# A change to a kernel

A Trainium2 kernel in raw Bass. Each change is traced through the code before it is run; then its result is given, and at the end why.

## The inputs

From the reference program:

~~~python
D_MODEL = 2048
BATCH = 1
SEQ = 256
DEPTH = 1
CTX_LEN = 256
GRID_W = 64
N_DIR = 2
D_MIX = D_MODEL
SSD_WIDTH = D_MIX // 2
GDN_WIDTH = D_MIX - SSD_WIDTH
SSD_HEAD_DIM = 64
SSD_HEADS = SSD_WIDTH // SSD_HEAD_DIM
SSD_GROUPS = 2
SSD_HEADS_PER_GROUP = SSD_HEADS // SSD_GROUPS
SSD_STATE = 128
SSD_CONV_DIM = SSD_WIDTH + 2 * SSD_GROUPS * SSD_STATE
GDN_HEAD_DIM = 128
GDN_HEADS = GDN_WIDTH // GDN_HEAD_DIM
GDN_CONV_DIM = 3 * GDN_WIDTH
CONV_K = 5
CHUNK = 128
EPS = 1e-6
OFF_XBC = D_MIX
OFF_DT = OFF_XBC + SSD_CONV_DIM
OFF_QKV = OFF_DT + N_DIR * SSD_HEADS
OFF_BETA = OFF_QKV + GDN_CONV_DIM
OFF_ALPHA = OFF_BETA + N_DIR * GDN_HEADS
IN_DIM = OFF_ALPHA + N_DIR * GDN_HEADS
DEPTH_2 = 2
ATTN_WIDTH = D_MODEL // 2
CONV_WIDTH = D_MODEL - ATTN_WIDTH
N_HEADS = 8
HEAD_DV = ATTN_WIDTH // N_HEADS
HEAD_DK = HEAD_DV // 2
N_CONV_GROUPS = 8
CONV_K_2 = 3
D_FF = 4 * D_MODEL
NUM_BUCKETS = 32
MAX_DISTANCE = 128
MAX_EXACT = NUM_BUCKETS // 2
Q_BLOCK = 128
NEG = -1e30
def setup_inputs(seed=0):
    out = dict(first_inputs(seed))
    for name, value in second_inputs(seed + 1).items():
        if name != "x":
            out[name + "_2"] = value
    return out
def setup_inputs(seed=0):
    import zlib
    import numpy as np
    out = dict(_drawn_inputs(seed))
    spreads = {}
    factors = {'conv_ssd_b': 4.064,
     'ssd_d': 2.739,
     'gdn_norm_w': 3.864,
     'q_norm_g_2': 7.083,
     'k_norm_g_2': 5.802,
     'lambda_q1_2': 2.673,
     'subln_g_2': 4.763}
    for name, (base, spread) in spreads.items():
        noise = np.random.default_rng([zlib.crc32(name.encode()), seed]).standard_normal(out[name].shape)
        drawn = base * np.exp(spread * noise) if base else spread * noise
        out[name] = jnp.asarray(drawn.astype(out[name].dtype))
    for name, factor in factors.items():
        out[name] = (out[name] * factor).astype(out[name].dtype)
    return out
~~~

## The kernel

This version passes the check below. Parts that the changes do not touch are left out, as marked.

~~~python
import math
import numpy as np
import concourse.bass as bass
from concourse import mybir
from contextlib import ExitStack
F32 = mybir.dt.float32
F32R = mybir.dt.float32r
ACT = mybir.ActivationFunctionType
ALU = mybir.AluOpType
AX = mybir.AxisListType
ds = bass.ds
P = 128
D = 2048
KT = D // P
L = 256
T = 512
C = T // P
ROW = 64
HG = 8
# ... lines 20 to 24 left out
LEVELS = 7
PACKED = 5
B32 = 32
# ... lines 28 to 35 left out
U_SMALL = 48 - N_GATE
U_GDN = U_SMALL + 1
U_BC = U_GDN + 4 * HG
U_SSD = U_BC + 4
# ... lines 40 to 45 left out
RAW = 4
# ... lines 47 to 52 left out
NATIVE = tuple(n for n in range(U_SMALL) if n % 4 == 2)
SPLIT = [n for n in range(U_SMALL + SPL) if n not in NATIVE]
# ... lines 55 to 57 left out
N_CONST = KEEP + (6 + 2 * LEVELS) * P
# ... lines 59 to 61 left out
                  ("conv_gdn", 24 * TAPS), ("sign", 1), ("dt_bias", 1), ("a_log", 1), ("mul", 1), ("skip", TS),
                  ("ssd_norm", TS), ("gdn_norm", 1), ("attn_norm", LAYERS * KT), ("mlp_norm", LAYERS * KT),
                  ("conv2", LAYERS * HEADS * 3), ("qg", LAYERS), ("kg", LAYERS), ("subln", LAYERS),
                  ("lam", LAYERS * 4 * DK)):
    PAR[_name] = (_at, _w)
    _at += _w
# ... lines 68 to 75 stand in the diff
MLP_ORDER = (("up", 0), ("up", 1), ("down", 0), ("up", 2), ("down", 1), ("up", 3), ("down", 2), ("down", 3))
ORDER = (("up", 0), ("up", 1), ("down", 0), ("up", 2), ("down", 1), ("up", 3), ("down", 2), ("down", 3))
KINDS_G = ("raw", "cum", "beta", "kb", "end", "dec")
KINDS_S = ("raw", "cum", "dt", "dte", "dec")
ORDER = ((2, 3, 0, 1), (3, 2, 1, 0))
def constants():
    i, j = np.arange(P)[:, None], np.arange(P)[None, :]
    out = np.zeros((P, N_CONST), np.float32)
    def put(name, k, a):
        at = CONST[name] + k * P
        out[:, at:at + P] = a
# ... lines 87 to 92 left out
    for d in range(2):
        le = i <= j if d == 0 else i >= j
        lt = j < i if d == 0 else j > i
        put("tri", d, le)
        put("pos", d, np.where(lt, 0.0, BIG))
# ... lines 98 to 113 stand in the diff
    n = np.maximum(dist, 0)
    exact = BUCKETS // 2
    nf = np.maximum(n, exact).astype(np.float32)
    ratio = np.log(nf / np.float32(exact)) / np.float32(math.log(128 / exact))
    large = exact + (ratio * np.float32(BUCKETS - exact)).astype(np.int32)
    bucket = np.where(n < exact, n, np.minimum(large, BUCKETS - 1))
    bucket = np.where(dist < 0, BUCKETS, bucket)
    return (np.arange(BUCKETS + 1)[:, None] == bucket[None, :]).astype(np.float32)
def ada_group(g):
    return g // 2 + (4 if g % 2 == 0 else 0)
def stream_row(n):
    if not isinstance(n, int):
        return n + N_GATE
    if U_BC <= n < U_SSD:
        return U_BC + BC_ORDER[n - U_BC] + N_GATE
# ... lines 129 to 131 left out
class Unit:
    def __init__(self, c, i=0, groups=1):
        self.c, self.i, self.groups = c, i, groups
        self.n = c + i * (4 * groups)
        self.raw = c % RAW
        self.turn = c // RAW + i * groups
        self.bank = c % 2
        early = c < U_SMALL + SPL and c in SPLIT
        order = SPLIT.index(c) if early else c - len(NATIVE)
        self.slot = order % SPL
        self.split = self.n - (c - order) + 1
# ... lines 143 to 146 left out
    def ahead(self, k):
        return Unit(self.c + k, self.i, self.groups)
class Chain:
# ... lines 150 to 152 left out
        self.before, self.per = self.base + self.n, per
        self.base, self.n = i * per + (self.before - start * per), 0
    def end(self, turns):
        assert self.n == self.per, f"{self.n} counted instructions in a turn, not {self.per}"
        self.base, self.n = self.before + turns * self.per, 0
    def add(self, instruction):
        instruction.then_inc(self.sem, 1)
        self.n += 1
        return self.base + self.n
    def wait(self, at=None):
        self.eng.wait_ge(self.sem, self.base + self.n if at is None else at)
    def link(self, instruction):
        self.add(instruction)
        self.wait()
def build(nc, stream, x_dram, const_dram, bucket_dram, par_dram, rel_dram, out_dram, scratch):
    ctx = ExitStack()
    with ctx:
# ... lines 170 to 173 left out
        def put(name, cols, dt=F32, at=None):
            if at is None:
                at = top["at"]
                top["at"] = at + 4 * cols
            assert at + 4 * cols <= 4 * 53200, (name, at + 4 * cols - 4 * 53200)
            assert at % 32 == 0, (name, at)
            return nc.alloc_sbuf_tensor_at(name, [P, cols], dt, offset=ARENA0 + at)
# ... lines 181 to 225 left out
        g_L = put("g_L", 8 * P)
        g_M = [put(f"g_M{j}", 8 * P) for j in range(2)]
        g_X = put("g_X", 8 * P)
        g_X32, g_U32, g_T32 = (g_X[:, k * 8 * B32:(k + 1) * 8 * B32] for k in range(3))
        g_U = put("g_U", 8 * P)
        g_T = put("g_T", 8 * P)
# ... lines 232 to 255 left out
        turned = put("turned", KT * L, at=shared)
        h_lo = put("h_lo", KT * L, F32R)
        mo = put("mo", KT * L, at=shared + 4 * KT * L)
        bias = put("bias", 2 * HEADS * L, at=4 * (RAW * D + 2 * SPL * D + SKEW + KT * L))
# ... lines 260 to 262 left out
        gate_raw = [put(f"gate_raw{k}", D, at=4 * (RAW * D + 2 * SPL * D + SKEW + KT * T + KT * L + k * D)) for k in range(2)]
# ... lines 264 to 280 left out
        psum = [ctx.enter_context(nc.psum_tensor(f"bank{k}", [P, 512], F32)) for k in range(8)]
        def K(name, k=0, w=P):
            at = CONST[name] + k * P
            return keep[:, at:at + w] if at < KEEP else masks[:, at - KEEP:at - KEEP + w]
# ... lines 285 to 287 left out
        IDENT, ONES = K("ident"), K("ones")
        EPS_C, QS_C, ONE_C, ZERO_C = (cols[:, k:k + 1] for k in range(4))
        raw_ready = [sem(f"raw_ready{r}") for r in range(RAW)]
        ld_x = [sem(f"ld_x{r}") for r in range(4)]
        gate_in = [sem(f"gate_in{r}") for r in range(2)]
        hi_ready, lo_ready, unit_done = sem("hi_ready"), sem("lo_ready"), sem("unit_done")
        names = """ld_par ld_masks ld_rel cols_set c_silu c_ready sq0 sq0_used x_sq x_sq_used ss1 rs1_ready coef_set shift_set
# ... lines 295 to 301 stand in the diff
            rel_mm rel_copy rel_out x_loaded ss_mm rs_ready h_hi_ready h_ready2 lam_e lam_d qk_f32 qk_sq rs_qk
            qk_ready qk_ss score_mm v_ready vt_mm vt_ready sc_ready p_exp p_ready pt_mm pt_ready
            av_mm av_sq av_ss av_rs attn_f32 attn_hi conv_f32 conv_hi yt_ready sx_upd relu_ready sq_relu hi_relu
            mlp_ready x_final out_done rel_set bias_ready dve_own act_own pool_own""".split()
        S = {n: sem(n) for n in names}
        def split_act(act, u):
            act.wait_ge(raw_ready[u.raw], (u.turn + 1) * 16)
            if u.frees is not None:
                act.wait_ge(unit_done, u.frees)
            act.copy(w_hi[u.slot][:], raw[u.raw][:]).then_inc(hi_ready, 1)
        def split_dve(dve, u):
            dve.wait_ge(hi_ready, u.split)
            dve.tensor_tensor(w_lo[u.slot][:], raw[u.raw][:], w_hi[u.slot][:], ALU.subtract).then_inc(lo_ready, 1)
        def unit_mm(pe, u, hi, lo, n, comes=None, order=None, part=(0, KT)):
            if part[0] == 0:
                pe.wait_ge(lo_ready, u.split)
# ... lines 318 to 336 left out
        def d3(ap, n):
            return ap.rearrange("p (a b) -> p a b", b=n)
        def rows4(ap):
            return ap.rearrange("p (r w) -> p r w", w=ROW + 2)[:, :, 0:ROW]
        def half_blocks(ap, level, d, which):
            w = 1 << level
            k = (d == 0) == (which == "new")
            return ap.rearrange("p (m two w) -> p m two w", two=2, w=w)[:, :, int(k)]
        def bc(ap2, n):
            return ap2.unsqueeze(2).broadcast_to([P, ap2.shape[1], n])
        def over(ap2, n):
            return ap2.unsqueeze(1).broadcast_to([P, n, ap2.shape[1]])
        block = ctx.enter_context(nc.Block())
        def tiles(eng, g, per, body, own=None):
            if g == 0:
# ... lines 352 to 356 left out
                if own:
                    own.end(2)
# ... lines 359 to 361 left out
        def pairs(eng, head, per=0, own=None):
# ... lines 363 to 369 left out
            if own:
                own.end(HEADS // 2 - 1)
        @block.sync
        def _(sp):
            def load(n, r):
                at = stream_row(n)
                sp.dma_start(raw[r][:], stream[ds(at, 1) if not isinstance(at, int) else slice(at, at + 1)]
                             .rearrange("a p m -> p (a m)")).then_inc(raw_ready[r], 16)
            def free(n):
                if n in NATIVE:
                    sp.wait_ge(unit_done, n + 1)
                else:
                    sp.wait_ge(lo_ready, Unit(n).split)
            for n in range(RAW):
                load(n, n)
            for r in range(4):
                sp.dma_start(d3(xr[:, r * 4 * T:(r + 1) * 4 * T], T),
                             x_dram[r * 512:(r + 1) * 512, :].rearrange("(k p) t -> p k t", p=P)).then_inc(ld_x[r], 16)
            for n in range(RAW, U_SMALL + RAW):
                free(n - RAW)
                load(n, n % RAW)
# ... lines 391 to 401 stand in the diff
                            sp.dma_start(d3(x_res[:], L), x_dram[:, 0:L].rearrange("(k p) t -> p k t", p=P)).then_inc(S["x_loaded"], 16)
                        if n == U_LAYER + 7:
                            sp.wait_ge(S["flip_read"], 8)
                            sp.dma_start(scratch[1], bias[:]).then_inc(S["rel_out"], 16)
            for n in range(N_SEQ // RAW * RAW, N_SEQ):
                sp.wait_ge(lo_ready, n - RAW + 1 - len(NATIVE))
                load(n, n % RAW)
            for q in range(4):
                sp.wait_ge(S["x_final"], 4 * (q + 1))
                sp.dma_start(out_dram[q * 512:(q + 1) * 512, :].rearrange("(k p) t -> p k t", p=P),
                             d3(x_res[:, q * 4 * L:(q + 1) * 4 * L], L)).then_inc(S["out_done"], 16)
            sp.wait_ge(S["out_done"], 64)
            sp.wait_ge(S["rel_out"], 32)
        @block.gpsimd
        def _(pool):
# ... lines 417 to 431 left out
            with pool.Fori(0, HG) as i:
                pool.wait_ge(S["tok_used"], i + 1)
# ... lines 434 to 445 left out
            pool.dma_start(d3(turned[:], L), bass.AP(scratch[0].tensor, 0, [[1, P], [DIST, 2 * HEADS], [1, L]])
# ... lines 447 to 450 left out
            own.link(pool.memset(n_acc[:], 0.0))
# ... lines 452 to 482 left out
        def _(pe):
            mm = pe.matmul
            def each(bank, pairs, w=P, at=0):
                for n, (lhs, rhs) in enumerate(pairs):
                    last = mm(psum[bank][:, at + n * w:at + (n + 1) * w], lhs, rhs, start=True, stop=True)
                return last
# ... lines 489 to 492 left out
            def blocks(buf, d, n=4):
                return [buf[:, (d * n + c) * P:(d * n + c + 1) * P] for c in range(n)]
# ... lines 495 to 497 left out
            mm(psum[5][0:16, 0:DIST], relb[0:BUCKETS + 1, :], onehot[0:BUCKETS + 1, :], start=True, stop=True).then_inc(S["rel_mm"], 1)
            def squares():
                pe.wait_ge(S["sq0_used"], KT)
                mm(psum[4][:], ONES, rs1[:], start=True, stop=True).then_inc(S["ss1"], 1)
# ... lines 502 to 517 left out
            def halves(u, out, q):
                for w, ready in ((w_hi, hi_ready), (w_lo, lo_ready)):
                    pe.wait_ge(ready, u.split)
                    for k in range(4):
                        m = mm(out[0:4, :], c4[:, (q * 4 + k) * 4:(q * 4 + k) * 4 + 4], w[u.slot][:, k * 512:(k + 1) * 512],
                               start=(q + k == 0 and w is w_hi), stop=(q * 4 + k == 15 and w is w_lo))
                m.then_inc(unit_done, 1)
            for g in range(2 * PAIRS):
                for q in range(4):
                    u = Unit(4 * g + q)
                    (native if u.n in NATIVE else halves)(u, psum[6 + g % 2], q)
                    if u.n == RAW + 1:
# ... lines 530 to 533 left out
            def first_unit(j, k0=0, k1=KT):
                unit_mm(pe, Unit(U_GDN + j), u_hi3, u_lo3, T if j in (1, 2) else L, part=(k0, k1))
# ... lines 536 to 539 left out
            turn(2, [sm_e[:, c * P:(c + 1) * P] for c in range(C)]).then_inc(S["sm_turned"], 1)
# ... lines 541 to 543 left out
            log = d3(tm[:], P)[:, :, 0:48]
            for d in range(2):
                mm(d3(psum[3][:, d * 192:d * 192 + 192], 48), K("tri", d), log, start=True, stop=True)
            mm(d3(psum[4][:, 0:192], 48), ONES, log, start=True, stop=True).then_inc(S["sm_sums"], 1)
            first_unit(2)
            first_unit(3)
            def head(i):
                def ahead(j, k0, k1):
                    unit_mm(pe, Unit(U_GDN + 4 + j, i), u_hi3, u_lo3, T if j in (1, 2) else L, part=(k0, k1))
                pe.wait_ge(S["gw_ready"], i + 1)
                for d in range(2):
                    m = each(6 + d, [(g_w[:, d * 4 + c:d * 4 + c + 1].broadcast_to([P, P]), K("tri", d)) for c in range(C)])
                m.then_inc(S["g_rows"], 1)
                pe.wait_ge(S["sq_ready"], i + 1)
                mm(psum[2][:], ONES, g_X[:, 0:T], start=True, stop=True)
                mm(psum[3][:, 0:L], ONES, g_X[:, T:T + L], start=True, stop=True).then_inc(S["g_ss"], 1)
                ahead(0, 0, KT)
                pe.wait_ge(S["kn_ready"], i + 1)
                kn = [g_k[:, c * P:(c + 1) * P] for c in range(C)]
                each(2, [(k, k) for k in kn]).then_inc(S["gram"], 1)
                each(3, [(kn[c], g_q[:, c * P:(c + 1) * P]) for c in range(2)]).then_inc(S["gram"], 1)
                ahead(1, 0, 8)
                pe.wait_ge(S["u32_set"], i + 1)
                ahead(1, 8, 9)
                def tiles32(bank, w, lhs, rhs):
                    for b in range(8):
                        for g in range(P // B32):
# ... lines 571 to 614 stand in the diff
                        b = d * 4 + c
                        if step:
                            pe.wait_ge(S["s_ready"], i * 6 + (2 * (step - 1) + d + 2))
                            mm(psum[2 + d][:, P:2 * P], kn[c], g_S[:, d * P:(d + 1) * P], start=True, stop=True
                               ).then_inc(S["ks_mm"], 1)
                        if step >= 2:
                            a = d * 2 + c
# ... lines 622 to 628 stand in the diff
                        if step:
                            pe.wait_ge(S["r_ready"], i * 6 + (2 * (step - 1) + d + 2))
                            r = g_r[:, d * P:(d + 1) * P]
                        else:
# ... lines 633 to 639 stand in the diff
                        pe.wait_ge(S["vn_ready"], i * 8 + (2 * step + d + 1))
                        v = g_vn[:, d * P:(d + 1) * P]
                        if step < 3:
                            mm(psum[2 + d][:, 0:P], g_ke[:, b * P:(b + 1) * P], v, start=True, stop=True).then_inc(S["s_mm"], 1)
                        if step >= 2:
                            a = d * 2 + c
                            m = mm(psum[4][:, c * P:(c + 1) * P], v, g_A[:, a * P:(a + 1) * P],
                                   start=False, stop=(step == 3), skip_group_check=True)
                m.then_inc(S["o_mm"], 1)
                pe.wait_ge(S["osq_ready"], i + 1)
                mm(psum[5][:, 0:L], ONES, g_X[:, 0:L], start=True, stop=True).then_inc(S["oss"], 1)
# ... lines 651 to 657 left out
            for g in range(2):
                m = turn(2 + g, [s_bt[:, g * T + c * P:g * T + (c + 1) * P] for c in range(C)])
            for g in range(2):
                m = each(4, [(s_bt[:, g * T + c * P:g * T + (c + 1) * P], s_ct[:, g * L + c * P:g * L + (c + 1) * P])
# ... lines 662 to 664 left out
            def group_sums(g):
                pe.wait_ge(S["grp_sq"], g + 1)
                for k in range(4):
                    m = mm(psum[5][:, 0:L], ONES, s_sq[:, k * L:(k + 1) * L], start=(k == 0), stop=(k == 3))
                m.then_inc(S["grp_ss"], 1)
            for t in range(TS):
# ... lines 671 to 674 left out
                for d in range(2):
                    m = each(3 + d, [(s_w[:, d * 8 + e:d * 8 + e + 1].broadcast_to([P, P]), K("tri", d))
# ... lines 677 to 679 left out
                turn(2, [s_x[t % 2][:, c * P:(c + 1) * P] for c in range(C)]).then_inc(S["s_tok"], 1)
# ... lines 681 to 688 left out
                for d in range(2):
                    m = each(5 + d, [(s_btok[:, g * T + c * P:g * T + (c + 1) * P],
# ... lines 691 to 719 left out
            def flip(k):
                if k >= 5:
                    pe.wait_ge(S["flip_read"], k - 4)
                mm(psum[2 + k % 5][:], K("flip"), turned[:, k * 512:(k + 1) * 512], start=True, stop=True).then_inc(S["flip_mm"], 1)
# ... lines 724 to 758 left out
            for l in range(LAYERS):
# ... lines 760 to 771 left out
                def squares_sum(i, j):
                    pe.wait_ge(S["av_sq"], at(i, j))
                    mm(psum[7][:, L:2 * L], ONES, b_os[:], start=True, stop=True).then_inc(S["av_ss"], 1)
                def head(i, j):
# ... lines 776 to 788 left out
                    mm(psum[2][:], K("blk"), b_qs[:], start=True, stop=True).then_inc(S["qk_ss"], 1)
# ... lines 790 to 793 left out
                    for m_ in range(2):
                        rows = slice(m_ * DK, (m_ + 1) * DK)
                        mm(psum[3 + m_][:, 0:L], b_qk[rows, P:L], b_qk[rows, L:2 * L], start=True, stop=True)
                        m = mm(psum[3 + m_][:, L:L + P], b_qk[rows, 0:P], b_qk[rows, L:L + P], start=True, stop=True)
# ... lines 798 to 803 left out
                for step in (turn_p, p_times_v, squares_sum):
                    step(HEADS // 2 - 1, 1)
# ... lines 806 to 829 left out
        def _(act):
            own = Chain(act, S["act_own"])
            f = act.activation
            def root(out, in_, tmp, scale, last, bias=None):
                own.link(f(tmp, in_, ACT.Ln, bias=EPS_C, scale=scale))
# ... lines 835 to 841 stand in the diff
                m = act.copy(rows4(g_pad[j][:, 2:PADW]), d3(bank[:, 0:L], ROW))
# ... lines 843 to 849 stand in the diff
                m = f(d3(out[:, 0:L], ROW), rows4(g_acc[j][:, 0:264]), ACT.Silu)
                if j:
                    m = f(out[:, L:T], g_acc[j][:, 264:520], ACT.Silu)
                return m
            def squared():
                f(g_X[:, 0:T], g_k[:], ACT.Square)
                f(g_X[:, T:T + L], g_q[:], ACT.Square).then_inc(S["sq_ready"], 1)
            def head(i, more):
                u = Unit(U_GDN, i)
# ... lines 859 to 861 left out
                act.copy(gate, psum[z.bank][:, 0:L])
# ... lines 863 to 865 left out
                own.link(f(g_M[0][:, 0:T], psum[2][:], ACT.Ln, bias=EPS_C))
                f(g_M[0][:, T:T + L], g_M[0][:, T:T + L], ACT.Exp, bias=QS_C, scale=-0.5)
                f(g_M[0][:, 0:T], g_M[0][:, 0:T], ACT.Exp, scale=-0.5).then_inc(S["gr_ready"], 1)
                split_act(act, z.ahead(2))
                act.wait_ge(S["dpre"], i + 1)
                f(g_L[:], g_L[:], ACT.Exp, scale=-1.0)
                f(g_A[:], g_A[:], ACT.Exp)
                f(g_qd[:, 0:L], psum[6][:, 0:L], ACT.Exp)
# ... lines 874 to 895 stand in the diff
                        for b in range(8):
                            k = kind * 8 + b
                            m = act.mul(out[:, b * P:(b + 1) * P], psum[bank][:, b % 4 * P:(b % 4 + 1) * P], g_w[:, k:k + 1])
                        if level == 4:
                            m.then_inc(S["tok_used"], 1)
                act.wait_ge(S["aq_ready"], i + 1)
                for step in range(4):
                    for d in range(2):
                        act.wait_ge(S["vn_mm"], i * 8 + (2 * step + d + 1))
                        act.copy(g_vn[:, d * P:(d + 1) * P], psum[6 + d][:, 0:P]).then_inc(S["vn_ready"], 1)
                    if more and step in (0, 1):
                        silu(i, 1, 2 * step)
                    if step == 2:
                        f(gate, gate, ACT.Silu)
                act.wait_ge(S["o_mm"], i + 1)
                f(g_X[:, 0:L], psum[4][:, 0:L], ACT.Square).then_inc(S["osq_ready"], 1)
# ... lines 912 to 918 left out
                if not more:
                    act.wait_ge(S["conv_done"], i * 3 + 4)
                    padded(Unit(U_BC + 3), 0)
            act.wait_ge(S["cols_set"], 1)
            act.wait_ge(S["ld_par"], 32)
            own.link(f(cs[:], par("c", 0, 2 * KT), ACT.Silu))
            act.copy(d3(c4[:], 4)[:, :, 0:2], d3(cs[:], 2)).then_inc(S["c_silu"], 1)
            for n in range(RAW):
                if n not in NATIVE:
                    split_act(act, Unit(n))
# ... lines 929 to 937 left out
            def modulation_row(g):
                act.wait_ge(unit_done, 4 * g + 4)
                act.copy(mrow[g % 2][0:4, :], psum[6 + g % 2][0:4, :]).then_inc(S["mrow_ready"], 1)
            def high(k):
                act.wait_ge(S["u_f32"], k + 1)
                act.wait_ge(S["shift_set"], k // 4 + 1)
                for v in range(2):
                    x = slice(k * T + v * L, k * T + (v + 1) * L)
# ... lines 946 to 972 left out
            act.copy(tm[:], psum[2][:]).then_inc(S["tm_ready"], 1)
# ... lines 974 to 992 left out
            def x_padded(u):
# ... lines 994 to 996 left out
                act.copy(s_pad[:, PADW:PADW + L], bank[:, L:T]).then_inc(S["sx_pad"], 1)
# ... lines 998 to 1022 left out
            act.copy(s_cb[:], psum[4][:]).then_inc(S["bc_tok"], 1)
# ... lines 1024 to 1030 left out
            def y_high(q):
                act.copy(a_hi[:, q * 1024:(q + 1) * 1024], x_res[:, q * 1024:(q + 1) * 1024]).then_inc(S["y_hi"], 1)
            for g in range(2):
                def tile(i, t, more):
                    act.wait_ge(S["s_pre"], i * 2 + (t + 1))
                    f(s_M[:], s_M[:], ACT.Exp)
                    f(s_C[:, 0:T], psum[3][:], ACT.Exp)
                    f(s_C[:, T:2 * T], psum[4][:], ACT.Exp).then_inc(S["s_exp"], 1)
                    if t == 4:
                        group_squares(0)
                    if t == 5:
                        group_root(0)
                    if more:
                        x_padded(Unit(U_SSD + 2 * t + 1, i))
                        x_silu(i, t + 1)
                        z_silu(i, t, Unit(U_SSD + 2 * t + 2, i))
                    else:
                        z_silu(i, t, Unit(U_SSD + 2 * t + 1, i))
# ... lines 1049 to 1080 left out
            def flipped(k):
                act.wait_ge(S["flip_mm"], k + 1)
                act.copy(bias[:, k * 512:(k + 1) * 512], psum[2 + k % 5][:]).then_inc(S["flip_read"], 1)
# ... lines 1084 to 1098 left out
            for l in range(LAYERS):
# ... lines 1100 to 1113 left out
                def pt_copy(i, j):
                    act.wait_ge(S["pt_mm"], at(i, j))
                    act.copy(b_pt[:], psum[6][:, 0:3 * P]).then_inc(S["pt_ready"], 1)
                def conv_high(i, j):
                    act.wait_ge(S["conv_f32"], at(i, j))
                    act.copy(a_hi[:, ds(i * (2 * L) + (HEADS + j) * L, L)], b_co[:]).then_inc(S["conv_hi"], 1)
# ... lines 1120 to 1125 left out
                def av_hi(i, j):
                    act.wait_ge(S["attn_f32"], at(i, j))
                    act.copy(a_hi[:, ds(i * (2 * L) + j * L, L)], b_o[:]).then_inc(S["attn_hi"], 1)
                def head(i, j):
# ... lines 1130 to 1148 left out
                    act.copy(b_vt[:], psum[5][:, 0:L]).then_inc(S["vt_ready"], 1)
# ... lines 1150 to 1165 left out
                for kind, q in MLP_ORDER:
                    def turn_(i, j):
                        u = Unit(c + j, i)
                        if kind == "up":
# ... lines 1170 to 1173 left out
                            act.copy(a_hi[:, ds(tile, L)], hbuf[:, (2 + j % 2) * L:(3 + j % 2) * L]).then_inc(S["hi_relu"], 1)
# ... lines 1175 to 1181 left out
        def _(dve):
            own = Chain(dve, S["dve_own"])
            tt, ts, stt = dve.tensor_tensor, dve.tensor_scalar, dve.scalar_tensor_tensor
# ... lines 1185 to 1200 left out
            tt(d3(c4[:], 4)[:, :, 2:4], d3(cs[:], 2), d3(c4[:], 4)[:, :, 0:2], ALU.subtract).then_inc(S["c_ready"], 1)
            dve.wait_ge(S["rel_mm"], 1)
            dve.tensor_copy(by_dist[0:16, :], psum[5][0:16, 0:DIST]).then_inc(S["rel_copy"], 1)
            def square_sum():
                for k in range(KT):
                    dve.wait_ge(S["sq0"], k + 1)
                    sq = xsq[:, (k % 2) * T:(k % 2 + 1) * T]
                    if k:
                        dve.wait_ge(S["sq0_used"], k)
                        tt(rs1[:], rs1[:], sq, ALU.add).then_inc(S["sq0_used"], 1)
                    else:
                        dve.tensor_copy(rs1[:], sq).then_inc(S["sq0_used"], 1)
            def coefs(p):
                dve.wait_ge(S["ada_cols"], 2 * p + 1)
                x = slice(32 + 8 * p, 40 + 8 * p)
                tt(d3(mods[:, x], 2), d3(psum[3][:, x], 2), bc(par("b_ada", 16 + 4 * p, 4), 2), ALU.add).then_inc(S["coef_set"], 1)
# ... lines 1217 to 1219 left out
            def shifts(p):
                dve.wait_ge(S["ada_cols"], 2 * p + 2)
                x = slice(8 * p, 8 * p + 8)
                tt(d3(mods[:, x], 2), d3(psum[5][:, x], 2), bc(par("b_ada", 4 * p, 4), 2), ALU.add).then_inc(S["shift_set"], 1)
# ... lines 1224 to 1272 left out
            tt(gend[:], gtot[:], gcum[:], ALU.subtract).then_inc(S["sm_cum"], 1)
# ... lines 1274 to 1297 left out
            dve.memset(g_r[:, P:2 * P], 0.0).then_inc(S["tok_used"], 1)
# ... lines 1299 to 1305 left out
            def head(i, more):
                u = Unit(U_GDN, i)
                dve.wait_ge(S["g_rows"], i + 1)
                for d in range(2):
                    for c in range(C):
                        b = (d * 4 + c) * P
                        stt(g_L[:, b:b + P], psum[6 + d][:, c * P:(c + 1) * P], col(1, d, c), K("pos", d), ALU.subtract, ALU.add)
                for d in range(2):
                    for c in range(2):
                        b = (d * 2 + c) * P
                        m = stt(g_A[:, b:b + P], psum[6 + d][:, c * P:(c + 1) * P], col(1, d, c), K("neg", d), ALU.subtract, ALU.add)
                m.then_inc(S["dpre"], 1)
                dve.wait_ge(S["gr_ready"], i + 1)
                tt(g_q[:], g_q[:], g_M[0][:, T:T + L], ALU.mult)
                tt(g_k[:], g_k[:], g_M[0][:, 0:T], ALU.mult).then_inc(S["kn_ready"], 1)
                split_dve(dve, u.ahead(5))
                dve.wait_ge(S["dexp"], i + 1)
                dve.wait_ge(S["gram"], i * 2 + 1)
                def decays(d):
                    for c in range(C):
                        b = (d * 4 + c) * P
                        m = stt(g_L[:, b:b + P], psum[2][:, c * P:(c + 1) * P], col(2, d, c), g_L[:, b:b + P], ALU.mult, ALU.mult)
                    return own.add(m)
                def half3(a, d):
                    return d3(a[:, d * 512:d * 512 + 512], P)
                def with_one(d):
                    return own.add(tt(half3(g_L, d), half3(g_L, d), over(IDENT, 4), ALU.add))
                def packed_mask(level):
                    at = CONST["level"] - KEEP
                    m = masks[:, at:at + 2 * LEVELS * P].rearrange("p (d r) -> p d r", d=2)[:, :, level * B32:(level + 1) * B32]
                    return m.unsqueeze(2).broadcast_to([P, 2, 4, B32])
                def packed(a):
                    return a.rearrange("p (d c j) -> p d c j", d=2, j=B32)
                def first_t32():
                    full = g_L[:].rearrange("p (d c j) -> p d c j", d=2, j=P)
                    for g in range(P // B32):
                        r = slice(g * B32, (g + 1) * B32)
                        m = tt(packed(g_T32)[r], full[r, :, :, r], packed_mask(0)[r], ALU.mult)
                    return own.add(m)
                def blocks32_to_full(out, src, d):
                    o = out[:, d * 512:d * 512 + 512].rearrange("p (c g j) -> p c g j", g=4, j=B32)
                    x = d3(src[:, d * P:(d + 1) * P], B32).unsqueeze(2).broadcast_to([P, 4, 4, B32])
                    k = d3(K("level", 2), B32).unsqueeze(1).broadcast_to([P, 4, 4, B32])
                    return tt(o, x, k, ALU.mult)
                l0 = decays(0)
                l1 = decays(1)
                own.wait(l0)
                with_one(0)
                own.wait(l1)
                own.wait(with_one(1))
# ... lines 1356 to 1371 stand in the diff
                            tt(g_A[:, d * L:(d + 1) * L], g_A[:, d * L:(d + 1) * L], psum[3][:, 0:L], ALU.mult)
                        for d in range(2):
                            m = tt(g_qd[:, d * L:(d + 1) * L], g_qd[:, d * L:(d + 1) * L], g_q[:], ALU.mult)
                        m.then_inc(S["aq_ready"], 1)
                    if level in SPLIT_AT:
                        split_dve(dve, u.ahead(SPLIT_AT[level]))
                    if level in CONV_AT:
                        (conv_head if more else conv_bc)(i, 1, CONV_AT[level])
# ... lines 1380 to 1395 stand in the diff
                        if step == 0:
                            m = dve.tensor_copy(s, add)
                        else:
                            m = stt(s, s, col(5, d, ORDER[d][step]), add, ALU.mult, ALU.add)
                        m.then_inc(S["s_ready"], 1)
                    for d in range(2):
                        c = ORDER[d][step + 1]
                        b = (d * 4 + c) * P
                        dve.wait_ge(S["ks_mm"], i * 6 + (2 * step + d + 1))
# ... lines 1405 to 1408 left out
                own.link(stt(g_vn[:], psum[4][:, 0:L], par("gdn_norm"), g_M[0][:, L:2 * L], ALU.mult, ALU.mult))
                z = x_res[:, ds(i * L + HG * L, L)]
                tt(z, z, g_vn[:], ALU.mult).then_inc(S["head_done"], 1)
# ... lines 1412 to 1414 left out
            split_dve(dve, Unit(U_GDN + 4))
# ... lines 1416 to 1419 left out
            own.end(HG - 1)
# ... lines 1421 to 1431 left out
            def y_low(q, n):
                dve.wait_ge(S["y_hi"], n)
                x = slice(q * 1024, (q + 1) * 1024)
                tt(a_lo[:, x], x_res[:, x], a_hi[:, x], ALU.subtract).then_inc(S["y_ready"], 1)
            conv_tile(0, 0)
            dve.wait_ge(S["bc_tok"], 1)
            for g in range(2):
                def tile(i, t, more):
                    u = Unit(U_SSD + 2 * t, i)
                    dve.wait_ge(S["s_rows"], i * 2 + (t + 1))
                    for d in range(2):
                        for e in range(4):
                            b = (d * 4 + e) * P
                            k = 16 + d * 8 + e
                            m = stt(s_M[:, b:b + P], psum[3 + d][:, e * P:(e + 1) * P], s_w[:, k:k + 1], K("neg", d),
# ... lines 1447 to 1461 left out
                    for n in (1, 2):
                        own.wait()
# ... lines 1464 to 1491 left out
                    tt(z, z, s_y[:], ALU.mult).then_inc(S["tile_done"], 1)
# ... lines 1493 to 1502 left out
            dve.tensor_reduce(small[:, 16:20], d3(b_s[:, 0:4 * DK], DK), AX.X, ALU.add).then_inc(S["lam_d"], 1)
# ... lines 1504 to 1539 left out
            for k in range(KT):
                own.wait()
# ... lines 1542 to 1544 left out
                tt(x, x, hbuf[:, (k % 4) * L:(k % 4 + 1) * L], ALU.add).then_inc(S["sx_upd"], 1)
# ... lines 1546 to 1552 left out
            for l in range(LAYERS):
# ... lines 1554 to 1560 left out
                def conv_low(i, j):
                    dve.wait_ge(S["conv_hi"], at(i, j))
                    y = ds(i * (2 * L) + (HEADS + j) * L, L)
                    tt(a_lo[:, y], b_co[:], a_hi[:, y], ALU.subtract).then_inc(S["yt_ready"], 1)
                def attn_low(i, j):
                    dve.wait_ge(S["attn_hi"], at(i, j))
                    y = ds(i * (2 * L) + j * L, L)
                    tt(a_lo[:, y], b_o[:], a_hi[:, y], ALU.subtract).then_inc(S["yt_ready"], 1)
                def head(i, j):
# ... lines 1570 to 1603 left out
                    own.wait()
# ... lines 1605 to 1624 left out
                    tt(b_co[:], b_co[:], b_gb[:], ALU.mult).then_inc(S["conv_f32"], 1)
# ... lines 1626 to 1707 left out
        at, w = PAR[name]
# ... lines 1709 to 1749 left out
~~~

## The check

Each version is built for the chip and then run in the instruction-level simulator with its race detector on. The run must end, and the outputs must be finite and agree with the reference within bounds. A version can fail by a data race, a semaphore race, a deadlock, NaN or inf, wrong values, a read of memory that it has not written, or a refusal by the build. The simulator fills memory that was never written with NaN and refuses most reads of bytes that still belong to an earlier tile. The race detector takes semaphore waits and drains, with what follows from them, as order. Queue order serves between TensorE's matmuls and transposes, except in the row-tile case below; on another engine it does not order a compute instruction's write after an earlier compute instruction's read, whatever the distance. It also counts as data races, when nothing orders them, two engines on one PSUM bank and 32-partition quadrant, reads included; two matmuls from different row tiles of one tiling mode into one bank and quadrant; and two Pool instructions in which different Q7 cores both read or both write the same 16 partitions, the cores being counted from each operand's start partition. A wait on an engine's compute instruction covers its earlier compute instructions. Most reads of SBUF or PSUM bytes last written under another tensor's name are refused, padding included.

## Change 1, to the kernel above

~~~diff
--- before.py
+++ after.py
@@ -68,8 +68,9 @@
 N_PAR = _at
 PADW = 4 * (ROW + 2) + 2
 PADT = PADW + L + 2
-FILL_X = (None, (1, 9, 11), (1, 13, 15), (2, 1, 3), (2, 5, 7))
-FILL_U = (None, ((1, 11, 13),), ((1, 15, KT), (2, 0, 1)), ((2, 3, 5),), ((2, 7, 11),))
+FILL_X = (None, (1, 9, 11), (1, 13, 15), (2, 1, 3), (2, 5, 7), (2, 10, 12), (3, 0, 2))
+FILL_U = (None, ((1, 11, 13),), ((1, 15, KT), (2, 0, 1)), ((2, 3, 5),), ((2, 7, 10),), ((2, 12, KT),), ((3, 2, 3),))
+FILL_STEP = ((None, (3, 4)), ((4, 5), (5, 7)), ((7, 8), (8, 10)), ((10, 11), (11, 13)))
 SPLIT_AT = {2: 6, 5: 7}
 CONV_AT = {3: 0, 4: 1, 6: 2}
 FILL = {5: (2, 11, KT), 6: (3, 0, 2)}
@@ -98,16 +99,14 @@
         put("neg", d, np.where(le, 0.0, -BIG))
         for level in range(LEVELS):
             s = 1 << level
-            turned_mask = d if level == 0 else 1 - d
-            a, b = (i, j) if (d if level >= PACKED else turned_mask) == 0 else (j, i)
+            a, b = (i, j) if (d if level == 0 else 1 - d) == 0 else (j, i)
             off = (a // (2 * s) == b // (2 * s)) & (a // s % 2 == 1) & (b // s % 2 == 0)
-            mask = (i == j) - 1.0 * off
-            if level >= PACKED:
-                put("level", d * LEVELS + level, mask)
-            else:
+            if level < PACKED:
                 at = CONST["level"] + d * LEVELS * P + level * B32
-                out[:, at:at + B32] = np.tile(mask[0:B32, 0:B32], (P // B32, 1))
+                out[:, at:at + B32] = np.tile(((i == j) - 1.0 * off)[0:B32, 0:B32], (P // B32, 1))
         put("level", d * LEVELS + 2, i // B32 == j // B32)
+        put("level", d * LEVELS + 3, -1.0)
+        put("level", d * LEVELS + 4, -1.0)
     return out
 def bucket_rows():
     dist = 255 - np.arange(DIST)
@@ -295,7 +294,7 @@
             gate_used gate_mm mo_sq mo_sq_used
             mrow_ready ada_cols u_f32 u_hi u_ready sm_lin sm_soft sm_mul sm_beta sm_turned tm_ready sm_sums
             sm_cum sm_exp left pads_set pad_ready conv_done gw_ready g_rows g_ss sq_ready gr_ready kn_ready gram ks_mm r_ready
-            dpre dexp tok_used aq_ready x_mm xp_ready u32_set x32_mm x32_ready full_u uu_mm ut_ready nw_mm
+            dpre dexp tok_used aq_ready u32_set x32_mm x32_ready full_u uu_mm ut_ready nw_mm
             vn_mm vn_ready s_mm s_ready o_mm osq_ready oss o_rs head_done bc_ready b_turned
             bc_tok sx_pad sx_conv sx_ready sw_ready s_rows s_tok s_pre s_exp s_de_ready s_mc_ready st_mm h_ready
             y_mm z_ready scaled tile_done grp_sq grp_ss grp_rs y_hi y_ready gw_late acc_ready turned_ready flip_mm flip_read
@@ -391,11 +390,13 @@
             for begin, end in ((U_SMALL // RAW + 1, U_BC // RAW), ((U_LAYER + 12) // RAW, N_SEQ // RAW)):
                 with sp.Fori(begin, end) as i:
                     for r in range(RAW):
-                        sp.wait_ge(lo_ready, i * RAW + (r - RAW + 1 - len(NATIVE)))
+                        late = int(end == U_BC // RAW and r == U_GDN % RAW)
+                        sp.wait_ge(lo_ready, i * RAW + (r + late - RAW + 1 - len(NATIVE)))
                         load(i * RAW + r, r)
                 if end == U_BC // RAW:
                     for n in range(end * RAW, (U_LAYER + 12) // RAW * RAW):
-                        sp.wait_ge(lo_ready, n - RAW + 1 - len(NATIVE))
+                        late = int(n in (U_BC, U_BC + RAW))
+                        sp.wait_ge(lo_ready, n + late - RAW + 1 - len(NATIVE))
                         load(n, n % RAW)
                         if n == U_WOUT + 9:
                             sp.wait_ge(S["y_ready"], 4)
@@ -571,44 +572,68 @@
                             r = slice(g * B32, (g + 1) * B32)
                             last = mm(psum[bank][r, b * w:(b + 1) * w], lhs(r, g, b), rhs(r, b), start=True, stop=True)
                     return last
-                for level in range(1, PACKED):
-                    tiles32(4, B32, lambda r, g, b: g_L[r, b * P + g * B32:b * P + (g + 1) * B32],
-                            lambda r, b: g_U32[r, b * B32:(b + 1) * B32]).then_inc(S["x32_mm"], 1)
+                def within32(level):
+                    return tiles32(4, B32, lambda r, g, b: g_L[r, b * P + g * B32:b * P + (g + 1) * B32],
+                                   lambda r, b: g_U32[r, b * B32:(b + 1) * B32])
+                def within32_new(level):
+                    return tiles32(6, B32 // 2, lambda r, g, b: g_T32[r, b * B32:(b + 1) * B32],
+                                   lambda r, b: half_blocks(g_X32[r, b * B32:(b + 1) * B32], level, b // 4, "new"))
+                def quarters32():
+                    for c in range(C):
+                        for g in (0, 2, 1, 3):
+                            b, o = (g % 2) * 4 + c, slice((g ^ 1) * B32, (g ^ 1) * B32 + B32)
+                            last = mm(psum[4][g * B32:(g + 1) * B32, c * B32:(c + 1) * B32], g_L[o, b * P + g * B32:b * P + (g + 1) * B32],
+                                      g_U32[o, b * B32:(b + 1) * B32], start=True, stop=True)
+                    return last
+                def quarters32_new():
+                    for c in range(C):
+                        x = slice(c * B32, (c + 1) * B32)
+                        for g in (0, 2, 1, 3):
+                            r, b = slice(g * B32, (g + 1) * B32), (g % 2) * 4 + c
+                            last = mm(psum[6][r, x], g_T32[r, b * B32:(b + 1) * B32], g_X32[r, x], start=True, stop=True)
+                        for g in (0, 3):
+                            r, o, b = slice(g * B32, (g + 1) * B32), slice((g ^ 1) * B32, (g ^ 1) * B32 + B32), (g % 2) * 4 + c
+                            last = mm(psum[5][o, x], g_X32[r, x], g_T32[r, b * B32:(b + 1) * B32],
+                                      start=True, stop=True)
+                    return last
+                def halves64():
+                    for c in range(C):
+                        for d in range(2):
+                            r, o, at = slice(d * 64, d * 64 + 64), slice(64 - d * 64, P - d * 64), (d * 4 + c) * P
+                            last = mm(psum[4][r, L + c * 64:L + (c + 1) * 64], g_L[o, at + d * 64:at + d * 64 + 64],
+                                      g_U[o, at + 64 - d * 64:at + P - d * 64], start=True, stop=True)
+                    return last
+                def halves64_new():
+                    for c in range(C):
+                        for d in range(2):
+                            r, at = slice(d * 64, d * 64 + 64), (d * 4 + c) * P + d * 64
+                            last = mm(psum[6 + d][r, L + c * 64:L + (c + 1) * 64], g_T[r, at:at + 64], g_X32[r, c * 64:(c + 1) * 64],
+                                      start=True, stop=True)
+                    return last
+                for level in range(1, LEVELS):
+                    m = within32(level) if level < PACKED else quarters32() if level == PACKED else halves64()
+                    m.then_inc(S["x32_mm"], 1)
                     j, k0, k1 = FILL_X[level]
                     ahead(j, k0, k1 - 1)
                     if level == 2:
                         pe.wait_ge(S["aq_ready"], i + 1)
                         turn(2, kn).then_inc(S["nw_mm"], 1)
                         turn(3, [g_v[:, c * P:(c + 1) * P] for c in range(C)]).then_inc(S["nw_mm"], 1)
-                    pe.wait_ge(S["x32_ready"], i * 4 + level)
+                    pe.wait_ge(S["x32_ready"], i * 6 + level)
+                    if level == 6:
+                        pe.wait_ge(S["ut_ready"], i * 8 + 6)
                     ahead(j, k1 - 1, k1)
-                    tiles32(6, B32 // 2, lambda r, g, b: g_T32[r, b * B32:(b + 1) * B32],
-                            lambda r, b: half_blocks(g_X32[r, b * B32:(b + 1) * B32], level, b // 4, "new")
-                            ).then_inc(S["uu_mm"], 1)
+                    m = within32_new(level) if level < PACKED else quarters32_new() if level == PACKED else halves64_new()
+                    m.then_inc(S["uu_mm"], 1)
                     for j, k0, k1 in FILL_U[level][:-1]:
                         ahead(j, k0, k1)
                     j, k0, k1 = FILL_U[level][-1]
                     ahead(j, k0, k1 - 1)
-                    if level < PACKED - 1:
+                    if level < 6:
                         pe.wait_ge(S["ut_ready"], i * 8 + level)
+                    if level == 6:
+                        pe.wait_ge(S["tok_used"], i + 2)
                     ahead(j, k1 - 1, k1)
-                for level in range(PACKED, LEVELS):
-                    for d in range(2):
-                        if level == PACKED:
-                            pe.wait_ge(S["full_u"], i * 2 + (d + 1))
-                        else:
-                            pe.wait_ge(S["ut_ready"], i * 8 + (4 + d + 1))
-                        each(4 + d, zip(blocks(g_L, d), blocks(g_U, d))).then_inc(S["x_mm"], 1)
-                    ahead(*FILL[level])
-                    if level == 5:
-                        pe.wait_ge(S["tok_used"], i + 2)
-                    for d in range(2):
-                        pe.wait_ge(S["xp_ready"], i * 4 + (2 * (level - PACKED) + d + 1))
-                        m = each(6 + d, [(t, half_blocks(x, level, d, "new")) for t, x in zip(blocks(g_T, d), blocks(g_X, d))], w=64)
-                        if level == 5:
-                            m = each(2 + d, [(x, half_blocks(t, level, d, "old"))
-                                             for t, x in zip(blocks(g_T, d), blocks(g_X, d))], w=64)
-                        m.then_inc(S["uu_mm"], 1)
                 for step in range(4):
                     for d in range(2):
                         c = ORDER[d][step]
@@ -622,7 +647,7 @@
                             mm(psum[4][:, c * P:(c + 1) * P], g_S[:, d * P:(d + 1) * P], g_qd[:, a * P:(a + 1) * P],
                                start=(step == 2 and d == 0), stop=False, skip_group_check=True)
                     if step:
-                        ahead(3, 3 * step + 1, 3 * step + 2)
+                        ahead(3, *FILL_STEP[step][0])
                     for d in range(2):
                         c = ORDER[d][step]
                         b = d * 4 + c
@@ -633,7 +658,7 @@
                             pe.wait_ge(S["ut_ready"], i * 8 + (6 + d + 1))
                             r = g_vb[:, b * P:(b + 1) * P]
                         mm(psum[6 + d][:, 0:P], g_U[:, b * P:(b + 1) * P], r, start=True, stop=True).then_inc(S["vn_mm"], 1)
-                    ahead(3, 3 * step + 2, 3 * step + 4)
+                    ahead(3, *FILL_STEP[step][1])
                     for d in range(2):
                         c = ORDER[d][step]
                         b = d * 4 + c
@@ -835,7 +860,9 @@
                 f(out, tmp, ACT.Exp, bias=ZERO_C if bias is None else bias, scale=-0.5).then_inc(S[last], 1)
             act.dma_start(keep[:], const_dram[:, 0:KEEP]).then_inc(S["ld_par"], 16)
             act.dma_start(pars[:, 0:N_PAR], par_dram).then_inc(S["ld_par"], 16)
-            def padded(u, j):
+            def quarter(a, g, d):
+                return d3(a[g * B32:(g + 1) * B32, d * 512:d * 512 + 512], P)[:, :, (g ^ 1) * B32:(g ^ 1) * B32 + B32]
+            def padded(u, j, split=True):
                 v = u.ahead(j)
                 act.wait_ge(unit_done, v.n + 1)
                 bank = psum[v.bank]
@@ -843,7 +870,8 @@
                 if j:
                     m = act.copy(g_pad[j][:, PADW:PADW + L], bank[:, L:T])
                 m.then_inc(S["pad_ready"], 1)
-                split_act(act, v.ahead(2))
+                if split:
+                    split_act(act, v.ahead(2))
             def silu(i, k, j):
                 out = (g_q, g_k, g_v)[j]
                 act.wait_ge(S["conv_done"], i * 3 + (k * 3 + j + 1))
@@ -874,22 +902,30 @@
                 f(g_qd[:, L:2 * L], psum[7][:, 0:L], ACT.Exp).then_inc(S["dexp"], 1)
                 padded(u.ahead(4), 0)
                 for level in range(1, LEVELS):
+                    act.wait_ge(S["uu_mm"], i * 6 + level)
                     if level < PACKED:
-                        act.wait_ge(S["uu_mm"], i * 8 + level)
                         for d in range(2):
                             m = act.copy(half_blocks(g_U32[:, d * P:(d + 1) * P], level, d, "new"),
                                          d3(psum[6][:, d * 64:(d + 1) * 64], 1 << level))
                         m.then_inc(S["ut_ready"], 1)
+                    elif level == PACKED:
+                        act.wait_ge(S["full_u"], i * 2 + 1)
+                        for g in (2, 1, 0, 3):
+                            m = act.copy(quarter(g_U, g, g % 2), d3(psum[6][g * B32:(g + 1) * B32, 0:P], B32))
+                        m.then_inc(S["ut_ready"], 1)
+                        act.wait_ge(S["full_u"], i * 2 + 2)
+                        for g in (1, 2):
+                            m = act.copy(quarter(g_T, g, 1 - g % 2), d3(psum[5][g * B32:(g + 1) * B32, 0:P], B32))
+                        m.then_inc(S["ut_ready"], 1)
+                        padded(u.ahead(4), 2, False)
                     else:
                         for d in range(2):
-                            act.wait_ge(S["uu_mm"], i * 8 + (4 + 2 * (level - PACKED) + d + 1))
-                            half = slice(d * 512, d * 512 + 512)
-                            m = act.copy(half_blocks(g_U[:, half], level, d, "new"), d3(psum[6 + d][:, 0:L], 1 << level))
-                            if level == 5:
-                                m = act.copy(half_blocks(g_T[:, half], level, d, "old"), d3(psum[2 + d][:, 0:L], 1 << level))
-                            m.then_inc(S["ut_ready"], 1)
-                    if level in (2, 5):
-                        padded(u.ahead(4), 1 if level == 2 else 2)
+                            r = slice(d * 64, d * 64 + 64)
+                            half = d3(g_U[r, d * 512:d * 512 + 512], P)[:, :, 64 - d * 64:P - d * 64]
+                            act.copy(half, d3(psum[6 + d][r, L:2 * L], 64)).then_inc(S["ut_ready"], 1)
+                        split_act(act, u.ahead(8))
+                    if level == 2:
+                        padded(u.ahead(4), 1)
                     if level in (3, 4):
                         out, kind, bank = ((g_ke, 3, 2), (g_vb, 2, 3))[level - 3]
                         act.wait_ge(S["nw_mm"], i * 2 + (level - 2))
@@ -1356,16 +1392,18 @@
                 own.wait(first_t32())
                 dve.transpose(g_U32, g_T32).then_inc(S["u32_set"], 1)
                 for level in range(1, LEVELS):
+                    dve.wait_ge(S["x32_mm"], i * 6 + level)
                     if level < PACKED:
-                        dve.wait_ge(S["x32_mm"], i * 4 + level)
                         tt(packed(g_X32), packed(psum[4][:, 0:8 * B32]), packed_mask(level), ALU.mult).then_inc(S["x32_ready"], 1)
                     else:
-                        for d in range(2):
-                            dve.wait_ge(S["x_mm"], i * 4 + (2 * (level - PACKED) + d + 1))
-                            if level == PACKED and d == 1:
-                                own.wait(full_t)
-                            tt(half3(g_X, d), d3(psum[4 + d][:], P), over(K("level", (1 - d) * LEVELS + level), 4), ALU.mult
-                               ).then_inc(S["xp_ready"], 1)
+                        k, w = ((0, P), (L, L))[level - PACKED]
+                        tt(g_X32[:, 0:w], psum[4][:, k:k + w], K("level", 3, w), ALU.mult).then_inc(S["x32_ready"], 1)
+                    if level == PACKED:
+                        blocks32_to_full(g_U, g_U32, 0)
+                        blocks32_to_full(g_U, g_U32, 1).then_inc(S["full_u"], 1)
+                        own.wait(turned)
+                        full_t = own.add(blocks32_to_full(g_T, g_T32, 1))
+                        blocks32_to_full(g_T, g_T32, 0).then_inc(S["full_u"], 1)
                     if level == 1:
                         dve.wait_ge(S["gram"], i * 2 + 2)
                         for d in range(2):
@@ -1380,16 +1418,13 @@
                     if level < PACKED:
                         dve.wait_ge(S["ut_ready"], i * 8 + level)
                         if level == PACKED - 1:
-                            for d in range(2):
-                                blocks32_to_full(g_U, g_U32, d).then_inc(S["full_u"], 1)
-                            own.link(dve.transpose(g_T32, g_U32))
-                            blocks32_to_full(g_T, g_T32, 0)
-                            full_t = own.add(blocks32_to_full(g_T, g_T32, 1))
+                            turned = own.add(dve.transpose(g_T32, g_U32))
                         else:
                             dve.transpose(g_T32, g_U32)
                 for step in range(3):
                     if step == 0:
                         dve.wait_ge(S["gw_late"], i + 1)
+                        own.wait(full_t)
                     for d in range(2):
                         dve.wait_ge(S["s_mm"], i * 6 + (2 * step + d + 1))
                         s, add = g_S[:, d * P:(d + 1) * P], psum[2 + d][:, 0:P]
~~~

### Trace

1. Hunks in order.
 - Fill tables: `FILL_X` and `FILL_U` grow to level 6; `FILL_STEP` is new.
 - Constants: masks for levels 5 and 6 go; "level" blocks 3 and 4 become -1.
 - Semaphores: `x_mm`, `xp_ready` go.
 - SP: two loads gain `late`, a larger `lo_ready` wait.
 - PE: levels 5 and 6 become `quarters32` (bank 4; then banks 6 and 5) and `halves64` (bank 4 upper half; then banks 6 and 7). `uu_mm`, `x32_mm`, `x32_ready` count 6 per head.
 - PE steps take `FILL_STEP`.
 - ACT: `quarter`, `padded(..., split)`, new copies at levels 5 and 6, `split_act(act, u.ahead(8))` moved to level 6.
 - DVE: `x32` product at all levels; `blocks32_to_full` moved to level 5; `turned`, `full_t` waits.

2. Do the counts agree? PE increments `x32_mm` and `uu_mm` once for each level 1 to 6, and the waits are `i * 6 + level`. DVE increments `x32_ready` six times. `ut_ready`: four for levels 1 to 4, two at level 5, two at level 6, so 8, matching `i * 8`; step 0 waits 7 and 8. `full_u` is 2 per head. Own chain: the removed `own.link` becomes `own.add`, and `full_t` still counts once, so the turn total holds.

3. Are the fills continuous? Unit 1: 9–11, 11–13, 13–15, 15–16. Unit 2: 0–1, 1–3, 3–5, 5–7, 7–10, 10–12, 12–16. Unit 3: 0–2, 2–3, 3–4, 4–5, 5–7, 7–8, 8–10, 10–11, 11–13. The old steps also ended at 13. `FILL_U[6]` gives the empty call `ahead(3, 2, 2)`; the old `(2, 0, 1)` gave `ahead(2, 0, 0)`, so an empty part already builds. The body of `unit_mm` is left out.

4. Is the algebra right at level 5? For d=0, g=0: `g_L[o, ...]` is block (1,0) and the rhs is U11, so bank 4 holds L10ᵀU11. Multiplied by -1 it is X. `g_T32[r]` as lhs gives T00ᵀX = U01, which ACT puts at row block 0, column block 1 by `quarter(g_U, 0, 0)`. Bank 5 gets XᵀT00 = T10 at quadrant 1, copied by `quarter(g_T, 1, 0)`. For d=1, g=1 and 3 give U10 and U32, and source 3 gives T23 at quadrant 2, copied by `quarter(g_T, 2, 1)`. Source quadrants 0 and 3 in bank 5 map to exactly the quadrants 1 and 2 that ACT reads, so nothing unwritten is read.

5. Are the missing T blocks (3,2) of d=0 and (0,1) of d=1 needed? `halves64_new` reads `g_T[r, at:at + 64]` with r in rows 0–63 for d=0 and 64–127 for d=1, so only (1,0) and (2,3) matter. The other off-diagonal blocks there are zeros from `blocks32_to_full`. Level 6: d=0 takes L rows 64–127, columns 0–63 and U rows and columns 64–127; the result lands in rows 0–63, columns 64–127 of `g_U`. The d=1 case is the mirror.

6. Are the -1 masks sound? Packed masks occupy columns 0–159 of each direction's part, block 2 starts at 256, and blocks 3 and 4 span 384–639. `K("level", 3, w)` with w=256 covers both. The packed-level selector `d if level == 0 else 1 - d` equals the old one for levels below 5.

7. Row tiles in one bank and quadrant? In bank 4 `quarters32` sends row tile g^1 to quadrant g, one per quadrant; `within32(4)` used row tile g there, but PE has since waited `x32_ready` 4. Bank 5 has one row tile per quadrant. `halves64` has 64-row tiles: rows 64–127 into quadrants 0–1, rows 0–63 into 2–3. No clash remains.

8. Two engines on one bank? DVE reads bank 4 after `x32_mm`, and PE waits `x32_ready` before proceeding. ACT reads bank 6, increments `ut_ready` to 5, then reads bank 5 while PE may write bank 4: different banks. Before bank 6 is written again: `if level == 6: pe.wait_ge(S["ut_ready"], i * 8 + 6)`. Step 0's product into bank 6 waits 7, and into bank 7 waits 8. Banks 2 and 3 lose their level-5 use; the wait on `tok_used` now stands at level 6, still before step 0.

9. SBUF order. `g_T32` is rewritten by `turned` after `ut_ready` 4, which follows `uu_mm` 4. PE reads it after `x32_ready` 5, a later DVE instruction whose wait covers the transpose; DVE's own read has `own.wait(turned)`, needed since the Trainium skill's VectorE page says a same-engine read-after-write is not safe by itself. ACT's write over DVE's `g_U` waits `full_u` i*2+1, over `g_T` i*2+2. PE's read of `g_U` in `halves64` follows `ut_ready` 5, which carries that order; `g_T` follows 6.

10. `g_X32` at level 6: DVE writes columns 0–255 after `x32_mm` 6, and PE's level-5 readers precede that matmul on PE. PE completes matmuls in program order, as the Trainium skill's TensorE page states. ACT's later Square into `g_X[:, 0:L]` waits `o_mm`.

11. Deadlock at level 5? ACT raises `ut_ready` 5 and 6 before `padded(u.ahead(4), 2, False)`, which needs unit 6. PE ends unit 6 after `ut_ready` 5. DVE issues both `full_u` after `x32_ready` 5, so ACT proceeds. At level 6 PE's `ahead(3, 0, 1)` waits for the split of unit 7: ACT did it in `padded` 1 at level 2, DVE at level 5, ahead of its wait on `x32_mm` 6. No cycle.

12. The moved `split_act` of unit 8: order 6, 7, 8, then the next z's split is kept, so the `hi_ready` values stand. DVE's half for unit 8 is in left-out lines; DVE's level-6 product precedes anything ACT needs for level 6.

13. `late` loads: load of u+8 now needs `lo_ready` of u+5, which `split_dve(dve, u.ahead(5))` gives early in head i, before ACT asks for unit 8. `U_BC` needs head 6's, `U_BC + RAW` needs head 7's, whose split is unconditional. The waits only grow, so no overwrite appears.

14. Legality: operand starts are at 0, 32, 64 and 96, with lhs and rhs on the same rows; ACT keeps its partitions and DVE and ACT write SBUF. These forms are allowed.

15. Weighing: no fault found. The riskiest new access is `halves64_new` reading `g_T` and rewriting bank 6; it closes with `pe.wait_ge(S["ut_ready"], i * 8 + 6)`. Left-out lines (`unit_mm`, the unit-8 split) leave some doubt. The forecast is a pass.

Verdict before the run: it passes the check (chance of passing: 82 in 100).

### Result

The version passed the check. It also gave the right result on a Trainium2 chip.

## Why change 1 passed

A near version failed with a data race:

~~~text
PsumBankConflict: PSUM bank conflict (core 0): PE WRITE(bank6) and the earlier Activation READ(bank6) both use PSUM bank 6, partitions 64-95, and nothing orders them: the earlier instruction is Activation instruction #163 and engine PE is only synchronized with Activation instructions through #162.
Prior Instruction I-11428 : ACT TensorCopy out=[dt.float32@g_U_105_set+66048:[[1024, 64], [128, 4], [1, 64]]] in=[dt.float32@bank6_set+33024:[[512, 64], [1, 256]]]  update:S[ut_ready]++1
[cut]
~~~

From that version to this one:

~~~diff
--- before.py
+++ after.py
@@ -391,9 +391,11 @@
                 with sp.Fori(begin, end) as i:
                     for r in range(RAW):
-                        sp.wait_ge(lo_ready, i * RAW + (r - RAW + 1 - len(NATIVE)))
+                        late = int(end == U_BC // RAW and r == U_GDN % RAW)
+                        sp.wait_ge(lo_ready, i * RAW + (r + late - RAW + 1 - len(NATIVE)))
                         load(i * RAW + r, r)
                 if end == U_BC // RAW:
                     for n in range(end * RAW, (U_LAYER + 12) // RAW * RAW):
-                        sp.wait_ge(lo_ready, n - RAW + 1 - len(NATIVE))
+                        late = int(n in (U_BC, U_BC + RAW))
+                        sp.wait_ge(lo_ready, n + late - RAW + 1 - len(NATIVE))
                         load(n, n % RAW)
                         if n == U_WOUT + 9:
@@ -606,5 +608,5 @@
                         for d in range(2):
                             r, at = slice(d * 64, d * 64 + 64), (d * 4 + c) * P + d * 64
-                            last = mm(psum[6][r, L + c * 64:L + (c + 1) * 64], g_T[r, at:at + 64], g_X32[r, c * 64:(c + 1) * 64],
+                            last = mm(psum[6 + d][r, L + c * 64:L + (c + 1) * 64], g_T[r, at:at + 64], g_X32[r, c * 64:(c + 1) * 64],
                                       start=True, stop=True)
                     return last
@@ -921,5 +923,5 @@
                             r = slice(d * 64, d * 64 + 64)
                             half = d3(g_U[r, d * 512:d * 512 + 512], P)[:, :, 64 - d * 64:P - d * 64]
-                            act.copy(half, d3(psum[6][r, L:2 * L], 64)).then_inc(S["ut_ready"], 1)
+                            act.copy(half, d3(psum[6 + d][r, L:2 * L], 64)).then_inc(S["ut_ready"], 1)
                         split_act(act, u.ahead(8))
                     if level == 2:
~~~

The easiest place to break is step 0 of the PE's chain. For d=0 it waits `pe.wait_ge(S["ut_ready"], i * 8 + (6 + d + 1))`, value 7, then `psum[6 + d][:, 0:P]` writes all 128 partitions of bank 6. At that point ACT may still be running its second level 6 copy, the one that raises `ut_ready` to 8.

Here that copy reads bank 7: `d3(psum[6 + d][r, L:2 * L], 64)`, and `halves64_new` writes `psum[6 + d][r, ...]`. So each wait covers the one ACT read of the bank it guards: 7 for bank 6, 8 for bank 7. Bank 6's earlier level 5 read is covered by `ut_ready` 6.

The near version kept both directions in `psum[6]`. Its message names an ACT read at `bank6_set+33024`, which is 64*512+256: partition 64, column 256, so the d=1 copy, #163. PE is synchronized only through #162, the d=0 copy. The PE write is not printed; it is likely the step 0, d=0 product. Its columns 0 to 127 are disjoint from 256 to 511, but the Trainium skill's PSUM page counts a collision by bank and 32-partition quadrant, not by address, and the check does the same.

The trace in hindsight. Step 8 decided it: "Step 0's product into bank 6 waits 7, and into bank 7 waits 8" is the pairing that the near version broke. It did not spell out that the level 6 reads are split over the same two banks, and step 15 named the `ut_ready` 6 wait as the closing line, which guards the level 5 read of bank 6 and not this one. The pass settles the doubts on the bodies left out: the empty `ahead(3, 2, 2)` part of step 3 and the split of unit 8 in step 12. Step 12 rested on left-out lines. Step 14's legality was asserted briefly; build and chip run bear it out.

To carry over. When two halves of a result are read out of PSUM by separate instructions with separate semaphore counts, check that each later whole-partition write waits for every read of its bank and quadrants, even where the columns differ; one bank per half makes the count match.
